# A change to a kernel

A Trainium2 kernel in Tile. Each change is traced through the code before it is run; then its result is given, and at the end why.

## The reference

~~~python
import jax, jax.numpy as jnp
from jax import lax
import numpy as np
D_MODEL = 1024
BATCH = 1
SEQ = 1024
DEPTH = 2
N_MIXERS = 2
NORM_EPS = 1e-5
DILATED_GROUPS = ((128, 1), (512, 4), (2048, 16))
N_GROUPS = len(DILATED_GROUPS)
ATTN_HEADS = 8
HEAD_DIM = D_MODEL // ATTN_HEADS
ATTN_WIDTH = ATTN_HEADS * HEAD_DIM
ATTN_IN = N_GROUPS * 3 * ATTN_WIDTH
ATTN_BLOCK = 128
ROPE_THETA = 10000.0
GLA_HEADS = 4
GLA_KEY_DIM = D_MODEL // 2
GLA_VAL_DIM = D_MODEL
GLA_DK = GLA_KEY_DIM // GLA_HEADS
GLA_DV = GLA_VAL_DIM // GLA_HEADS
GLA_GATE_RANK = 16
GLA_GATE_NORMALIZER = 16.0
GLA_CHUNK = 64
GLA_IN = 2 * GLA_KEY_DIM + 2 * GLA_VAL_DIM + GLA_GATE_RANK
D_FF = 4 * D_MODEL
kernel_name = "hybrid_dilated_attn_gla_sqrelu"
def rmsnorm(x, w):
    xf = x.astype(jnp.float32)
    y = xf * lax.rsqrt(jnp.mean(xf * xf, axis=-1, keepdims=True) + NORM_EPS)
    return (y * w.astype(jnp.float32)).astype(x.dtype)
def rope_tables(seq_len, dim):
    pos = jnp.arange(seq_len, dtype=jnp.float32)
    inv_freq = ROPE_THETA ** (-jnp.arange(0, dim, 2, dtype=jnp.float32) / dim)
    ang = pos[:, None] * inv_freq[None, :]
    return jnp.cos(ang), jnp.sin(ang)
def apply_rope(t, cos, sin):
    tf = t.astype(jnp.float32)
    half = tf.shape[-1] // 2
    t1, t2 = tf[..., :half], tf[..., half:]
    c = cos[None, :, None, :]
    s = sin[None, :, None, :]
    return jnp.concatenate([t1 * c - t2 * s, t2 * c + t1 * s], axis=-1)
def dilated_group_attention(q, k, v, dil, n_back):
    B, S, H, D = q.shape
    L = S // dil
    def to_res(t):
        return t.reshape(B, L, dil, H, D).transpose(0, 2, 3, 1, 4)
    C = min(ATTN_BLOCK, L)
    nb = -(-L // C)
    Lp = nb * C
    K = n_back + C
    qr = jnp.pad(to_res(q), ((0, 0), (0, 0), (0, 0), (0, Lp - L), (0, 0)))
    qr = qr.reshape(B, dil, H, nb, C, D)
    kv_pad = ((0, 0), (0, 0), (0, 0), (n_back, Lp - L), (0, 0))
    kr = jnp.pad(to_res(k), kv_pad)
    vr = jnp.pad(to_res(v), kv_pad)
    idx = jnp.arange(nb)[:, None] * C + jnp.arange(K)[None, :]
    kb = kr[:, :, :, idx, :]
    vb = vr[:, :, :, idx, :]
    s = jnp.einsum('bzhnqd,bzhnkd->bzhnqk', qr, kb)
    qi = jnp.arange(C)[:, None]
    kj = jnp.arange(K)[None, :]
    rel = qi - kj + n_back
    key_idx = jnp.arange(nb)[:, None, None] * C + kj[None] - n_back
    mask = (rel >= 0) & (rel <= n_back) & (key_idx >= 0)
    s = jnp.where(mask, s, -jnp.inf)
    m = jnp.max(s, axis=-1, keepdims=True)
    p = jnp.exp(s - m)
    l = jnp.sum(p, axis=-1)
    o = jnp.einsum('bzhnqk,bzhnkd->bzhnqd', p, vb) / l[..., None]
    lse = m[..., 0] + jnp.log(l)
    o = o.reshape(B, dil, H, Lp, D)[:, :, :, :L]
    o = o.transpose(0, 3, 1, 2, 4).reshape(B, S, H, D)
    lse = lse.reshape(B, dil, H, Lp)[:, :, :, :L]
    lse = lse.transpose(0, 3, 1, 2).reshape(B, S, H)
    return o, lse
def dilated_attention(h, w_in, w_out):
    B, S, _ = h.shape
    qkv = (h @ w_in).reshape(B, S, N_GROUPS, 3, ATTN_HEADS, HEAD_DIM)
    cos, sin = rope_tables(S, HEAD_DIM)
    outs, lses = [], []
    for g, (window, dil) in enumerate(DILATED_GROUPS):
        q = apply_rope(qkv[:, :, g, 0], cos, sin) * (HEAD_DIM ** -0.5)
        k = apply_rope(qkv[:, :, g, 1], cos, sin)
        v = qkv[:, :, g, 2].astype(jnp.float32)
        o_g, lse_g = dilated_group_attention(q, k, v, dil, window // dil)
        outs.append(o_g)
        lses.append(lse_g)
    alpha = jax.nn.softmax(jnp.stack(lses, axis=0), axis=0)
    o = jnp.sum(alpha[..., None] * jnp.stack(outs, axis=0), axis=0)
    return o.reshape(B, S, ATTN_WIDTH).astype(h.dtype) @ w_out
def gla_mixer(h, w_in, w_gate_up, b_gate, norm_w, w_out):
    B, S, _ = h.shape
    nc = S // GLA_CHUNK
    proj = h @ w_in
    s1 = GLA_KEY_DIM
    s2 = 2 * GLA_KEY_DIM
    s3 = s2 + GLA_VAL_DIM
    s4 = s3 + GLA_VAL_DIM
    q, k, v = proj[..., :s1], proj[..., s1:s2], proj[..., s2:s3]
    g_out, gate_lr = proj[..., s3:s4], proj[..., s4:]
    gk = gate_lr @ w_gate_up + b_gate
    log_a = jax.nn.log_sigmoid(gk.astype(jnp.float32)) / GLA_GATE_NORMALIZER
    def chunked(t, d):
        t = t.astype(jnp.float32).reshape(B, nc, GLA_CHUNK, GLA_HEADS, d)
        return t.transpose(0, 3, 1, 2, 4)
    qc = chunked(q, GLA_DK) * (GLA_DK ** -0.5)
    kc = chunked(k, GLA_DK)
    vc = chunked(v, GLA_DV)
    b = jnp.cumsum(chunked(log_a, GLA_DK), axis=-2)
    b_last = b[..., -1:, :]
    q_t = qc * jnp.exp(b)
    k_t = kc * jnp.exp(-b)
    causal = jnp.tril(jnp.ones((GLA_CHUNK, GLA_CHUNK), dtype=bool))
    A = jnp.where(causal, jnp.einsum('bhncd,bhnsd->bhncs', q_t, k_t), 0.0)
    o_intra = jnp.einsum('bhncs,bhnsv->bhncv', A, vc)
    U = jnp.einsum('bhncd,bhncv->bhndv', kc * jnp.exp(b_last - b), vc)
    decay = jnp.exp(b_last[..., 0, :])
    def step(state, inp):
        u, a = inp
        return a[..., None] * state + u, state
    init = jnp.zeros((B, GLA_HEADS, GLA_DK, GLA_DV), jnp.float32)
    _, s_prev = lax.scan(step, init, (jnp.moveaxis(U, 2, 0), jnp.moveaxis(decay, 2, 0)))
    s_prev = jnp.moveaxis(s_prev, 0, 2)
    o = o_intra + jnp.einsum('bhncd,bhndv->bhncv', q_t, s_prev)
    o = o.transpose(0, 2, 3, 1, 4).reshape(B, S, GLA_HEADS, GLA_DV)
    o = rmsnorm(o, norm_w)
    gate = jax.nn.silu(g_out.astype(jnp.float32)).reshape(B, S, GLA_HEADS, GLA_DV)
    o = (o * gate).reshape(B, S, GLA_VAL_DIM).astype(h.dtype)
    return o @ w_out
def sq_relu_mlp(h, w_up, w_down):
    a = jax.nn.relu(h @ w_up)
    return (a * a) @ w_down
def setup_inputs(seed: int = 0) -> dict:
    key = jax.random.key(seed)
    ks = jax.random.split(key, 16)
    n_attn = (DEPTH + 1) // N_MIXERS
    n_gla = DEPTH // N_MIXERS
    def w(k, shape, fan_in):
        return jax.random.normal(k, shape, jnp.float32) * (fan_in ** -0.5)
    def gain(k, shape):
        return 1.0 + 0.02 * jax.random.normal(k, shape, jnp.float32)
    return {
        "x": jax.random.normal(ks[0], (BATCH, SEQ, D_MODEL), jnp.float32),
        "norm_mix_w": gain(ks[1], (DEPTH, D_MODEL)),
        "norm_mlp_w": gain(ks[2], (DEPTH, D_MODEL)),
        "final_norm_w": gain(ks[3], (D_MODEL,)),
        "attn_w_in": w(ks[4], (n_attn, D_MODEL, ATTN_IN), D_MODEL),
        "attn_w_out": w(ks[5], (n_attn, ATTN_WIDTH, D_MODEL), ATTN_WIDTH),
        "gla_w_in": w(ks[6], (n_gla, D_MODEL, GLA_IN), D_MODEL),
        "gla_w_gate_up": w(ks[7], (n_gla, GLA_GATE_RANK, GLA_KEY_DIM), GLA_GATE_RANK),
        "gla_b_gate": 0.02 * jax.random.normal(ks[8], (n_gla, GLA_KEY_DIM), jnp.float32),
        "gla_norm_w": gain(ks[9], (n_gla, GLA_DV)),
        "gla_w_out": w(ks[10], (n_gla, GLA_VAL_DIM, D_MODEL), GLA_VAL_DIM),
        "mlp_w_up": w(ks[11], (DEPTH, D_MODEL, D_FF), D_MODEL),
        "mlp_w_down": w(ks[12], (DEPTH, D_FF, D_MODEL), D_FF),
    }
def reference(x, norm_mix_w, norm_mlp_w, final_norm_w, attn_w_in, attn_w_out,
              gla_w_in, gla_w_gate_up, gla_b_gate, gla_norm_w, gla_w_out,
              mlp_w_up, mlp_w_down):
    for i in range(DEPTH):
        h = rmsnorm(x, norm_mix_w[i])
        j = i // N_MIXERS
        if i % N_MIXERS == 0:
            x = x + dilated_attention(h, attn_w_in[j], attn_w_out[j])
        else:
            x = x + gla_mixer(h, gla_w_in[j], gla_w_gate_up[j], gla_b_gate[j],
                              gla_norm_w[j], gla_w_out[j])
        h = rmsnorm(x, norm_mlp_w[i])
        x = x + sq_relu_mlp(h, mlp_w_up[i], mlp_w_down[i])
    return rmsnorm(x, final_norm_w)
_drawn_inputs = setup_inputs
def setup_inputs(seed=0):
    import zlib
    import numpy as np
    out = dict(_drawn_inputs(seed))
    spreads = {}
    factors = {'norm_mix_w': 2.924,
     'final_norm_w': 9.054,
     'gla_b_gate': 8.0,
     'gla_norm_w': 20.291,
     'norm_mlp_w': 2.728}
    for name, (base, spread) in spreads.items():
        noise = np.random.default_rng([zlib.crc32(name.encode()), seed]).standard_normal(out[name].shape)
        drawn = base * np.exp(spread * noise) if base else spread * noise
        out[name] = __import__('jax').numpy.asarray(drawn.astype(out[name].dtype))
    for name, factor in factors.items():
        out[name] = (out[name] * factor).astype(out[name].dtype)
    return out
~~~

## The kernel

This version passes the check below.

~~~python
import math
from collections import deque
from contextlib import ExitStack
import concourse.bass as bass
import concourse.tile as tile
from concourse import mybir
from concourse._compat import with_exitstack
F32 = mybir.dt.float32
F32R = mybir.dt.float32r
BF16 = mybir.dt.bfloat16
U32 = mybir.dt.uint32
AF = mybir.ActivationFunctionType
OP = mybir.AluOpType
AX = mybir.AxisListType
PSUM = bass.MemoryType.PSUM
DRAM = bass.MemoryType.DRAM
P = 128
D = 1024
S = 1024
NB = S // P
KT = D // P
HEADS = 8
HD = 128
AW = HEADS * HD
NG = 3
FF = 4096
EPS = 1e-5
GH = 4
DK = 128
DV = 256
RANK = 16
CH = 64
GNORM = 16.0
NEG = -1e30
RAW = 4
@with_exitstack
def hybrid_trunk(ctx, tc, x, norm_mix, norm_mlp, norm_fin, a_in, a_out, g_in, g_up, g_b, g_nw,
                 g_out, m_up, m_down, tab, msk, gmask, ident_d, out):
    nc = tc.nc
    pe, act, dve, pool, sp = nc.tensor, nc.scalar, nc.vector, nc.gpsimd, nc.sync
    cst = ctx.enter_context(tc.tile_pool(name="cst", bufs=1))
    wk = ctx.enter_context(tc.tile_pool(name="wk", bufs=1))
    psp = ctx.enter_context(tc.tile_pool(name="psp", bufs=8, space=PSUM))
    drp = ctx.enter_context(tc.tile_pool(name="drp", bufs=1, space=DRAM))
    ctx.enter_context(tc.manual_schedule())
    def h8(shape, dt, name):
        return wk.tile(shape, dt, name=name, tag="h8", bufs=12)
    def k4(shape, dt, name):
        return wk.tile(shape, dt, name=name, tag="k4", bufs=20)
    def t2(shape, dt, name):
        return wk.tile(shape, dt, name=name, tag="t2", bufs=7)
    def r6(shape, name):
        return wk.tile(shape, F32, name=name, tag="r6", bufs=2)
    def sm(shape, name):
        return wk.tile(shape, F32, name=name, tag="sm", bufs=16)
    def bank(name):
        return psp.tile([P, 512], F32, name=name, tag="ps", bufs=8)
    now = [0]
    rate = [1]
    timed = []
    steps = deque()
    def later(n, fn):
        timed.append((now[0] + n, fn))
    def run_due():
        while True:
            due = next((e for e in timed if e[0] <= now[0]), None)
            if due is None:
                return
            timed.remove(due)
            due[1]()
    def tick():
        now[0] += 1
        run_due()
        for _ in range(rate[0]):
            if steps:
                steps.popleft()()
        W.pump()
    def faster(n):
        rate[0] = n
    def settle():
        while timed:
            now[0] += 1
            run_due()
    def drain_steps():
        while steps:
            steps.popleft()()
            now[0] += 1
            run_due()
    class Weights:
        def __init__(self):
            self.slots = []
            self.ndma = 0
            self.nprep = 0
            self.used = 0
            self.freed = 0
            self.limit = 5
            self.second = pool
            self.parts = {}
            self.raws = {}
        def add(self, src):
            self.slots.append(src)
        def dma(self):
            n = self.ndma
            if n < len(self.slots):
                self.ndma += 1
                src = self.slots[n]
                self.raws[n] = wk.tile([P] + list(src.shape[1:]), F32, name="raw", tag="raw", bufs=RAW)
                sp.dma_start(self.raws[n], src)
        def prep(self, eng=pool):
            n = self.nprep
            while self.ndma <= n:
                self.dma()
            src = self.raws.pop(n)
            self.nprep += 1
            hi = k4(list(src.shape), F32R, "whi")
            lo = k4(list(src.shape), F32R, "wlo")
            act.activation(hi, src, AF.Copy)
            eng.tensor_tensor(lo, src, hi.bitcast(F32), op=OP.subtract)
            self.parts[n] = (hi, lo)
        def pump(self):
            while self.ndma < min(self.nprep + RAW, len(self.slots)):
                self.dma()
            n = min(2, len(self.slots) - self.nprep, self.limit - self.nprep + self.freed)
            if n == 2:
                self.prep(dve)
            if n > 0:
                self.prep(self.second)
        def take(self, n):
            while self.nprep < self.used + n:
                self.prep(dve)
            got = [self.parts.pop(i) for i in range(self.used, self.used + n)]
            self.used += n
            return got
        def free(self, n):
            self.freed += n
    W = Weights()
    def cols(w, c0, n, k0=0, nk=KT):
        return w.rearrange("(kt p) c -> p kt c", p=P)[:, k0:k0 + nk, c0:c0 + n]
    def add_wide(w, c0):
        for j in range(4):
            W.add(cols(w, c0, 512, 2 * j, 2))
    def add_two(w, c0, c1):
        W.add(cols(w, c0, 128))
        W.add(cols(w, c1, 128))
    def add_rows(w, k0):
        for k in range(2):
            W.add(w[P * (k0 + k):P * (k0 + k + 1), :])
    a_in, a_out, g_in, g_out = a_in[0], a_out[0], g_in[0], g_out[0]
    def plan_mlp(i):
        up = lambda c: add_two(m_up[i], 256 * c, 256 * c + 128)
        down = lambda c: add_rows(m_down[i], 2 * c)
        nch = FF // 256
        up(0)
        for c in range(nch - 2):
            up(c + 1)
            down(c)
        up(nch - 1)
        down(nch - 2)
        down(nch - 1)
    for quad in range(2):
        for g in range(NG):
            add_wide(a_in, g * 3 * AW + 2 * AW + 512 * quad)
            for h in range(4 * quad, 4 * quad + 4):
                add_two(a_in, g * 3 * AW + HD * h, g * 3 * AW + AW + HD * h)
    for k in range(0, KT, 2):
        add_rows(a_out, k)
    plan_mlp(0)
    for pair in range(2):
        if pair == 1:
            add_two(g_in, 512 + DK * 2, DK * 2)
        add_wide(g_in, 1024 + 512 * pair)
        if pair == 0:
            W.add(cols(g_in, 3072, RANK))
        add_wide(g_in, 2048 + 512 * pair)
        for h in ((0, 1), (3,))[pair]:
            add_two(g_in, 512 + DK * h, DK * h)
    for k in range(0, KT, 2):
        add_rows(g_out, k)
    plan_mlp(1)
    ident = cst.tile([P, P], F32, name="ident")
    masks = cst.tile([P, 384], F32, name="masks")
    def load_norm_w(row):
        t = r6([P, D], "wbc")
        sp.dma_start(t, bass.AP(tensor=row.tensor, offset=row.offset, ap=[[0, P], [1, D]]))
        return t
    def mm3(ps, sh, sl, mh, ml, start, stop):
        pe.matmul(ps, sh, mh, start=start, stop=False)
        pe.matmul(ps, sh, ml, start=False, stop=False)
        pe.matmul(ps, sl, mh, start=False, stop=stop)
    def split(hi, lo, src, on_act=True):
        if on_act:
            act.activation(hi, src, AF.Copy)
        else:
            dve.tensor_copy(hi, src)
        dve.tensor_tensor(lo, src, hi.bitcast(F32), op=OP.subtract)
    def rstd_of(ss, n, scale):
        v = sm([P, n], "v")
        y = sm([P, n], "y")
        t = sm([P, n], "t")
        dve.tensor_scalar(v, ss, scale, EPS, op0=OP.mult, op1=OP.add)
        act.activation(t, v, AF.Ln)
        act.activation(y, t, AF.Exp, scale=-0.5)
        dve.tensor_tensor(t, y, y, op=OP.mult)
        dve.tensor_tensor(t, t, v, op=OP.mult)
        dve.tensor_scalar(t, t, -0.5, 1.5, op0=OP.mult, op1=OP.add)
        dve.tensor_tensor(y, y, t, op=OP.mult)
        return y
    def row_rstd(rows):
        n = len(rows)
        ss = sm([P, n], "ss")
        for i, r in enumerate(rows):
            junk = t2([P, D], BF16, "junk")
            act.activation(junk, r, AF.Square, accum_out=ss[:, i:i + 1])
        return rstd_of(ss, n, 1.0 / D)
    def new_hT():
        return ([h8([P, 2, S], F32R, "hTh") for _ in range(4)],
                [h8([P, 2, S], F32R, "hTl") for _ in range(4)])
    def norm_scale(rows, wbc):
        y = row_rstd(rows)
        xn = []
        for i, r in enumerate(rows):
            t = k4([P, D], F32, "xn")
            dve.scalar_tensor_tensor(t, r, y[:, i:i + 1], wbc, op0=OP.mult, op1=OP.mult)
            xn.append(t)
        return xn
    def transpose_pair(src, hi, lo):
        ps = bank("pT").rearrange("p (k t) -> p k t", k=2)
        for k in range(2):
            for i in range(2):
                pe.transpose(ps[:, k, 128 * i:128 * i + 128], src(k, i), ident)
        split(hi, lo, ps)
    def norm_T(xn, pair, hT):
        for kp in range(4):
            norm_T1(xn, pair, kp, hT)
    def norm_T1(xn, pair, kp, hT):
        transpose_pair(lambda k, i: xn[i][:, 256 * kp + 128 * k:256 * kp + 128 * k + 128],
                       hT[0][kp][:, :, 256 * pair:256 * pair + 256],
                       hT[1][kp][:, :, 256 * pair:256 * pair + 256])
    def mov(hT, kt, half):
        return tuple(t[kt // 2][:, kt % 2, 512 * half:512 * half + 512] for t in hT)
    def stat(hT, kt, lo, step=1):
        return tuple(t[kt // 2][:, kt % 2, lo:lo + (P - 1) * step + 1:step] for t in hT)
    def dense_T(w, hT, half, done, m=P):
        ps = bank("pd")
        for kt in range(KT):
            a, b = mov(hT, kt, half)
            mm3(ps[:m, :], w[0][:, kt, :], w[1][:, kt, :], a, b, kt == 0, kt == KT - 1)
            if kt == 3:
                tick()
        done(ps)
        tick()
    def values(blocks):
        w = W.take(4)
        V = [h8([P, 4, 512], F32, "V") for _ in range(2)]
        dense_wide(w, hT, blocks, lambda n, ps: act.activation(V[n // 4][:, n % 4, :], ps, AF.Copy), True)
        return V
    def dense_wide(w, hT, blocks, done, last=False):
        for n, (lo, step) in enumerate(blocks):
            ps = bank("pd")
            for kt in range(KT):
                a, b = stat(hT, kt, lo, step)
                wh, wl = w[kt // 2]
                mm3(ps, a, b, wh[:, kt % 2, :], wl[:, kt % 2, :], kt == 0, kt == KT - 1)
                if last and n == len(blocks) - 1 and kt % 2:
                    W.free(1)
                if kt == 3:
                    tick()
            done(n, ps)
            tick()
    act.preload_act_table_set("natural_log_exp_and_others")
    x0 = []
    for p in range(NB // 2):
        t = h8([P, 2, D], F32, "x0")
        for i in range(2):
            sp.dma_start(t[:, i, :], x[0, 256 * p + 128 * i:256 * p + 128 * i + 128, :])
        x0.append(t)
        if p == 0:
            wbc = load_norm_w(norm_mix[0])
            sp.dma_start(ident, ident_d)
            for _ in range(RAW):
                W.dma()
    sp.dma_start(masks, msk)
    hT = new_hT()
    V = None
    def first_values():
        w = None
        V = [h8([P, 4, 512], F32, "V") for _ in range(2)]
        xn = [norm_scale([x0[0][:, i, :]], wbc)[0] for i in range(2)]
        for p in range(NB // 2):
            if p == 0:
                for kp in range(4):
                    norm_T1(xn, 0, kp, hT)
                    W.prep(pool if kp % 2 else dve)
                w = W.take(4)
            else:
                norm_T(xn, p, hT)
            if p + 1 < NB // 2:
                xn = norm_scale([x0[p + 1][:, 0, :], x0[p + 1][:, 1, :]], wbc)
            dense_wide(w, hT, [(128 * b, 1) for b in (2 * p, 2 * p + 1)],
                       lambda n, ps, p=p: act.activation(V[p // 2][:, (2 * p + n) % 4, :], ps, AF.Copy),
                       p == NB // 2 - 1)
        return V
    og = [drp.tile([S, NG, HD + 2], F32, name=f"og{h}") for h in range(HEADS)]
    oscr = drp.tile([S, D], F32, name="oscr")
    xscr = drp.tile([S, D], F32, name="xscr")
    def rope(ps, half, g, dst):
        a = t2([P, 512], F32, "ra")
        b = t2([P, 512], F32, "rb")
        sl = slice(512 * half, 512 * half + 512)
        dve.tensor_tensor(a, ps, ctab[:, 0, sl], op=OP.mult)
        dve.tensor_tensor(b[0:64, :], ps[64:128, :], ctab[64:128, 1, sl], op=OP.mult)
        dve.tensor_tensor(b[64:128, :], ps[0:64, :], ctab[0:64, 1, sl], op=OP.mult)
        if g == 0:
            pool.tensor_tensor(dst[:, sl], a, b, op=OP.add)
        else:
            r = 4 if g == 1 else 8
            n = 512 // r
            o = dst.rearrange("p (r m) -> p r m", r=r)[:, :, n * half:n * half + n]
            pool.tensor_tensor(o, a.rearrange("p (m r) -> p r m", r=r),
                               b.rearrange("p (m r) -> p r m", r=r), op=OP.add)
    def blocks_of(g):
        if g == 0:
            return [(128 * b, 1) for b in range(NB)]
        if g == 1:
            return [(r + 512 * b, 4) for r in range(4) for b in range(2)]
        return [(r, 8) for r in range(8)]
    def keys_of(g, b):
        if g == 0:
            return (128 * (b - 1), 2, 0) if b else (0, 1, 128)
        if g == 1:
            return (256 * (b // 2), 2, 0) if b % 2 else (128 * b, 1, 128)
        return (128 * b, 1, 256)
    scale = HD ** -0.5
    def attention_unit(g, h, qT, kT, V):
        st = {}
        def s_step(j):
            ps = bank("pS").rearrange("p (i k) -> p i k", i=2)
            pt = k4([P, 2, 256], F32, "pt")
            if j % 2 == 0:
                st["row"] = t2([P, 4, HD + 2], F32, "orow")
            row = st["row"]
            st[j] = (pt, row)
            for i in range(2):
                b = 2 * j + i
                k0, n, m0 = keys_of(g, b)
                pe.matmul(ps[:, i, :128 * n], qT[:, 128 * b:128 * b + 128], kT[:, k0:k0 + 128 * n],
                          start=True, stop=True)
            for i in range(2):
                b = 2 * j + i
                k0, n, m0 = keys_of(g, b)
                r = 2 * (j % 2) + i
                dve.tensor_tensor_reduce(pt[:, i, :128 * n], ps[:, i, :128 * n], masks[:, m0:m0 + 128 * n],
                                         -scale, 1e38, op0=OP.add, op1=OP.min,
                                         accum_out=row[:, r, HD + 1:HD + 2])
                act.activation(pt[:, i, :128 * n], pt[:, i, :128 * n], AF.Exp, scale=-1.0,
                               bias=row[:, r, HD + 1:HD + 2], accum_out=row[:, r, HD:HD + 1])
        def t_step(j):
            pt, row = st[j]
            ps = bank("pP")
            pT = k4([P, 512], F32, "pT")
            n = 0
            for i in range(2):
                for s in range(keys_of(g, 2 * j + i)[1]):
                    pe.transpose(ps[:, 128 * n:128 * n + 128], pt[:, i, 128 * s:128 * s + 128], ident)
                    n += 1
            act.activation(pT[:, :128 * n], ps[:, :128 * n], AF.Copy)
            st[j] = (pT, row)
        def o_step(j):
            pT, row = st.pop(j)
            if j % 2 == 0:
                st["po"] = bank("pO").rearrange("p (b d) -> p b d", d=HD)
            po = st["po"]
            n = 0
            for i in range(2):
                b = 2 * j + i
                k0, nk, _ = keys_of(g, b)
                for s in range(nk):
                    kb = k0 // 128 + s
                    pe.matmul(po[:, 2 * (j % 2) + i, :], pT[:, 128 * n:128 * n + 128],
                              V[kb // 4][:, kb % 4, HD * (h % 4):HD * (h % 4) + HD],
                              start=(s == 0), stop=(s == nk - 1))
                    n += 1
            if j % 2:
                act.activation(row[:, :, 0:HD], po, AF.Copy)
                to = og[h][:, g, :]
                if g == 0:
                    sp.dma_start(to.rearrange("(b p) c -> p b c", p=P)[:, 2 * j - 2:2 * j + 2, :], row)
                elif g == 1:
                    for n in range(2):
                        sp.dma_start(to.rearrange("(b p r) c -> r p b c", p=P, r=4)[j - 1 + n],
                                     row[:, 2 * n:2 * n + 2, :])
                else:
                    sp.dma_start(to.rearrange("(p r) c -> p r c", r=8)[:, 2 * j - 2:2 * j + 2, :], row)
        return s_step, t_step, o_step
    pipe = deque()
    def push_unit(unit):
        for j in range(4):
            def step(j=j):
                unit[0](j)
                if len(pipe) >= 1:
                    pipe[-1][0][1](pipe[-1][1])
                if len(pipe) >= 2:
                    u, jj = pipe.popleft()
                    u[2](jj)
                pipe.append((unit, j))
            steps.append(step)
    def flush_pipe():
        def a():
            pipe[-1][0][1](pipe[-1][1])
            u, jj = pipe.popleft()
            u[2](jj)
        def b():
            u, jj = pipe.popleft()
            u[2](jj)
        steps.append(a)
        steps.append(b)
    def merge_load(h, half):
        rows = r6([P, 4, NG, HD + 2], "rows")
        sp.dma_start(rows, og[h][512 * half:512 * half + 512].rearrange("(t p) g c -> p t g c", p=P))
        return rows
    def merge_weights(rows):
        d = sm([P, 4, NG], "md")
        e = sm([P, 4, NG], "me")
        z = sm([P, 4], "mz")
        dve.tensor_reduce(z, rows[:, :, :, HD + 1], axis=AX.X, op=OP.min)
        dve.tensor_tensor(d, z.unsqueeze(2).to_broadcast([P, 4, NG]), rows[:, :, :, HD + 1], op=OP.subtract)
        act.activation(e, d, AF.Exp)
        return d, e, z
    def merge(rows, d, e, z):
        dve.tensor_tensor(d, e, rows[:, :, :, HD], op=OP.mult)
        dve.tensor_reduce(z, d, axis=AX.X, op=OP.add)
        dve.reciprocal(z, z)
        dve.tensor_tensor(e, e, z.unsqueeze(2).to_broadcast([P, 4, NG]), op=OP.mult)
        o12 = rows.rearrange("p t g c -> p (t g) c")[:, :, 0:HD]
        dve.tensor_tensor(o12, o12, e.rearrange("p t g -> p (t g)").unsqueeze(2).to_broadcast([P, NG * 4, HD]),
                          op=OP.mult)
        o = t2([P, 4, HD], F32, "om")
        pool.tensor_tensor(o, rows[:, :, 0, 0:HD], rows[:, :, 1, 0:HD], op=OP.add)
        pool.tensor_tensor(o, o, rows[:, :, 2, 0:HD], op=OP.add)
        return o
    def merges(h, done):
        rows, part = {}, {}
        def load(half):
            rows[half] = merge_load(h, half)
        def start(half):
            part[half] = merge_weights(rows[half])
        def finish(half):
            done(h, half, merge(rows.pop(half), *part.pop(half)))
        return load, start, finish
    def push_merges(g, h):
        if g == NG - 1:
            if h % 4 > 1:
                join(h - 2)
            if h % 4 > 0:
                joins[h - 1] = merges(h - 1, merged)
                load = joins[h - 1][0]
                steps.append(lambda: (load(0), load(1)))
    def join(h):
        load, start, finish = joins.pop(h)
        steps.append(lambda: start(0))
        steps.append(lambda: (finish(0), start(1)))
        steps.append(lambda: finish(1))
    joins = {}
    oT1 = {}
    def second(n, kp):
        if (n, kp) not in oT1:
            oT1[n, kp] = (k4([P, 2, 512], F32R, "o1h"), k4([P, 2, 512], F32R, "o1l"))
        return oT1[n, kp]
    def t_half1(p, kp, o):
        hi, lo = second(p // 2, kp)
        sl = slice(256 * (p % 2), 256 * (p % 2) + 256)
        transpose_pair(lambda k, i: o[i][:, 128 * k:128 * k + 128], hi[:, :, sl], lo[:, :, sl])
    def t_head(h, half, o):
        kp, k = divmod(h - 4, 2)
        hi, lo = second(half, kp)
        ps = bank("pT")
        for b in range(4):
            pe.transpose(ps[:, 128 * b:128 * b + 128], o[:, b, :], ident)
        split(hi[:, k, :], lo[:, k, :], ps)
    def merged(h, half, o):
        if h < 4:
            sp.dma_start(oscr[512 * half:512 * half + 512, HD * h:HD * h + HD].rearrange("(b p) c -> p b c", p=P), o)
        else:
            later(4, lambda: t_head(h, half, o))
    def ahead_h8(pairs):
        t = h8([P, 4, 512], F32, "ol")
        sp.dma_start(t, oscr[512 * pairs:512 * pairs + 512, 0:512].rearrange("(b p) c -> p b c", p=P))
        return [t[:, 0:2, :], t[:, 2:4, :]]
    def ahead_k4(p):
        t = k4([P, 2, 512], F32, "ol")
        sp.dma_start(t, oscr[256 * p:256 * p + 256, 0:512].rearrange("(b p) c -> p b c", p=P))
        return t
    for quad in range(2):
        for g in range(NG):
            if quad == 0 and g == 0:
                V = first_values()
                ctab = h8([P, 2, S], F32, "tab")
                sp.dma_start(ctab, tab)
            else:
                V = values(blocks_of(g))
            for h in range(4 * quad, 4 * quad + 4):
                if quad and g == NG - 1 and h == HEADS - 1:
                    ol = ahead_h8(0)
                if quad and g == NG - 1 and h == 5:
                    W.limit = 3
                w = W.take(2)
                qT = k4([P, S], F32, "qT")
                kT = k4([P, S], F32, "kT")
                for i, dst in enumerate((qT, kT)):
                    for half in range(2):
                        dense_T(w[i], hT, half, lambda ps, half=half, dst=dst: rope(ps, half, g, dst))
                    W.free(1)
                unit = attention_unit(g, h, qT, kT, V)
                if quad and g == NG - 1 and h == HEADS - 1:
                    break
                def start(unit=unit, g=g, h=h):
                    push_unit(unit)
                    push_merges(g, h)
                later(2, start)
            if quad == 0 or g < NG - 1:
                settle()
                flush_pipe()
        if quad == 0:
            joins[3] = merges(3, merged)
            join(2)
            load = joins[3][0]
            steps.append(lambda load=load: (load(0), load(1)))
            steps.append(lambda: None)
            steps.append(lambda: None)
            join(3)
    reached = set()
    def drain_to(mark):
        while mark not in reached:
            steps.popleft()()
            now[0] += 1
            run_due()
    def tail(unit):
        before = len(steps)
        push_unit(unit)
        flush_pipe()
        u = [steps.pop() for _ in range(len(steps) - before)][::-1]
        join(HEADS - 3)
        j = [steps.pop() for _ in range(3)][::-1]
        a, b = (merges(h, merged) for h in (HEADS - 2, HEADS - 1))
        steps.extend([
            u[0], j[0], u[1], j[1], u[2], lambda: a[0](0), u[3], j[2], u[4], lambda: None,
            u[5], lambda: None, lambda: None, lambda: b[0](0), lambda: a[1](0), lambda: None,
            lambda: a[2](0), lambda: a[0](1), lambda: None, lambda: b[1](0), lambda: None, lambda: b[2](0),
            lambda: reached.add((0, 0)), lambda: b[0](1), lambda: a[1](1), lambda: None,
            lambda: a[2](1), lambda: None, lambda: b[1](1), lambda: None,
            lambda: b[2](1), lambda: reached.add((0, 1))])
    tail(unit)
    def out_proj(layer, src_x, wbc_row, o):
        oT = ([h8([P, 2, S], F32R, "oTh") for _ in range(2)], [h8([P, 2, S], F32R, "oTl") for _ in range(2)])
        xs = [h8([P, 2, D], F32, "xs") for _ in range(4)]
        def load_x(tb):
            if tb < NB:
                sp.dma_start(xs[tb // 2][:, tb % 2, :], src_x[128 * tb:128 * tb + 128, :])
        load_x(0)
        load_x(1)
        def turn(p):
            if p < 4:
                t = o[p]() if callable(o[p]) else o[p]
                for kp in range(2):
                    transpose_pair(lambda k, i: t[:, i, 256 * kp + 128 * k:256 * kp + 128 * k + 128],
                                   oT[0][kp][:, :, 256 * p:256 * p + 256], oT[1][kp][:, :, 256 * p:256 * p + 256])
        rate[0] = 2 - layer
        W.limit = 4
        W.second = pool if layer else dve
        turn(0)
        w = W.take(4)
        def add_block(tb, lhs, w, n):
            last = tb == NB - 1 and n == 1
            ps = bank("pd")
            for k in range(4):
                a, b = lhs(k)
                wh, wl = w[k]
                mm3(ps, a, b, wh[:, 512 * n:512 * n + 512], wl[:, 512 * n:512 * n + 512], k == 0, k == 3)
                if last:
                    W.free(1)
            xx = xs[tb // 2][:, tb % 2, 512 * n:512 * n + 512]
            dve.tensor_tensor(xx, ps, xx, op=OP.add)
            tick()
        for tb in range(NB):
            if tb % 2 == 0:
                turn(tb // 2 + 1)
                if layer and tb < 4:
                    o.append(ahead_k4(tb // 2 + 2))
                if not layer and tb == 0:
                    o.extend(ahead_h8(1))
            load_x(tb + 2)
            if tb == NB - 2:
                W.limit = 6
            for n in range(2):
                add_block(tb, lambda k: tuple(t[k // 2][:, k % 2, 128 * tb:128 * tb + 128] for t in oT), w, n)
        drain_to((layer, 0))
        W.second = pool
        W.limit = 5
        w = W.take(4)
        wbc = load_norm_w(wbc_row)
        hT = new_hT()
        for tb in range(NB):
            if tb == 2:
                drain_to((layer, 1))
            for n in range(2):
                add_block(tb, lambda k: tuple(t[:, k % 2, 128 * (tb % 4):128 * (tb % 4) + 128]
                                              for t in oT1[tb // 4, k // 2]), w, n)
            if tb % 2:
                norm_after(xs, tb // 2, wbc, hT, 4 if tb < NB - 1 else 3)
        oT1.clear()
        rate[0] = 1
        return xs, hT
    def norm_after(xs, pair, wbc, hT, lag, spill=None):
        xn = norm_scale([xs[pair][:, 0, :], xs[pair][:, 1, :]], wbc)
        if spill is not None:
            sp.dma_start(spill[256 * pair:256 * pair + 256, :].rearrange("(i p) d -> p i d", p=P), xs[pair])
        later(lag, lambda: norm_T(xn, pair, hT))
    def mlp(xs, hT, next_norm, spill, final):
        nch = FF // 256
        aT = {}
        def up(c):
            w = W.take(2)
            aT[c] = [(k4([P, S], F32R, "ah"), k4([P, S], F32R, "al")) for _ in range(2)]
            for half in range(2):
                if half == 1:
                    settle()
                for f in range(2):
                    def done(ps, f=f, half=half):
                        sl = slice(512 * half, 512 * half + 512)
                        r = t2([P, 512], F32, "r")
                        hi, lo = aT[c][f]
                        act.activation(r, ps, AF.Relu)
                        dve.scalar_tensor_tensor(r, ps, 0.0, r, op0=OP.max, op1=OP.mult)
                        act.activation(hi[:, sl], r, AF.Copy)
                        pool.tensor_tensor(lo[:, sl], r, hi[:, sl].bitcast(F32), op=OP.subtract)
                    dense_T(w[f], hT, half, done)
            W.free(2)
        def down(chunks, after=None):
            w = W.take(2 * len(chunks))
            a = [t for c in chunks for t in aT.pop(c)]
            nf = len(a)
            for tb in range(NB):
                for n in range(2):
                    ps = bank("pd")
                    for f in range(nf):
                        hi, lo = (t[:, 128 * tb:128 * tb + 128] for t in a[f])
                        wh, wl = (t[:, 512 * n:512 * n + 512] for t in w[f])
                        mm3(ps, hi, lo, wh, wl, f == 0, f == nf - 1)
                        if tb == NB - 1 and n == 1:
                            W.free(1)
                    xx = xs[tb // 2][:, tb % 2, 512 * n:512 * n + 512]
                    dve.tensor_tensor(xx, ps, xx, op=OP.add)
                    if n or nf > 2:
                        tick()
                    if after is not None:
                        after(tb, n)
        up(0)
        for c in range(nch - 2):
            up(c + 1)
            down([c])
        W.limit = 6
        up(nch - 1)
        W.limit = 5
        wbc = load_norm_w(next_norm)
        if final:
            sums = {}
            def after(tb, n):
                if n == 0:
                    sums[tb] = sm([P, 2], "ss")
                ss = sums[tb]
                r = xs[tb // 2][:, tb % 2, :]
                junk = t2([P, 512], F32, "junk")
                act.activation(junk, r[:, 512 * n:512 * n + 512], AF.Square, accum_out=ss[:, n:n + 1])
                if n == 0:
                    return
                def rest():
                    v = sm([P, 1], "v")
                    dve.tensor_tensor(v, ss[:, 0:1], ss[:, 1:2], op=OP.add)
                    y = rstd_of(v, 1, 1.0 / D)
                    o = k4([P, D], F32, "fin")
                    for j in range(2):
                        sl = slice(512 * j, 512 * j + 512)
                        dve.scalar_tensor_tensor(o[:, sl], r[:, sl], y[:, 0:1], wbc[:, sl], op0=OP.mult, op1=OP.mult)
                        if tb == NB - 1:
                            sp.dma_start(out[0, 128 * tb:128 * tb + 128, sl], o[:, sl])
                    if tb < NB - 1:
                        sp.dma_start(out[0, 128 * tb:128 * tb + 128, :], o)
                later(1, rest)
            down([nch - 2, nch - 1], after)
            settle()
            return None
        hT2 = new_hT()
        def after(tb, n):
            if tb % 2 and n:
                norm_after(xs, tb // 2, wbc, hT2, 4, spill)
        down([nch - 2, nch - 1], after)
        return hT2
    xs, hT = out_proj(0, x[0], norm_mlp[0], ol)
    hT = mlp(xs, hT, norm_mix[1], xscr, False)
    gc = r6([P, 1412], "gc")
    gup, reset, gnw = gc[:RANK, 0:512], gc[:, 512:1024], gc[:, 1024:1280]
    gm, bgate = gc[:, 1280:1408].bitcast(U32), gc[:, 1408:1412]
    sp.dma_start(gm, gmask)
    sp.dma_start(bgate, g_b[0].rearrange("(h p) -> p h", p=P))
    sp.dma_start(gup, g_up[0])
    sp.dma_start(gnw, bass.AP(tensor=g_nw.tensor, offset=g_nw.offset, ap=[[0, P], [1, DV]]))
    zero = cst.tile([P, DV], F32, name="zero")
    pool.memset(zero, 0.0)
    pool.memset(reset, 1.0)
    pool.memset(reset.rearrange("p (c s) -> p c s", s=CH)[:, :, 0:1], 0.0)
    AM = k4([P, NB, P], F32, "AM")
    pool.memset(AM, 0.0)
    nat = [(128 * b, 1) for b in range(NB)]
    lrT = None
    def gla_unit(h, V, G, q_t, k_t, kd, dec):
        st = {"S": {0: zero}}
        hc = DV * (h % 2)
        def a_step(j):
            ps = bank("pA").rearrange("p (b c) -> p b c", c=P)
            for i in range(4):
                b = 4 * j + i
                pe.matmul(ps[:, i, :], k_t[:, 128 * b:128 * b + 128], q_t[:, 128 * b:128 * b + 128],
                          start=True, stop=True)
            dve.copy_predicated(AM[:, 4 * j:4 * j + 4, :], gm[:, None, :].to_broadcast([P, 4, P]), ps)
        def u_step(b):
            cs = [c for c in (2 * b, 2 * b + 1) if c < 2 * NB - 1]
            ps = {c: bank("pU")[:, :DV] for c in cs}
            for c in cs:
                i = c % 2
                pe.matmul(ps[c], kd[64 * i:64 * i + 64, b, :], V[b // 4][64 * i:64 * i + 64, b % 4, hc:hc + DV],
                          start=True, stop=True)
            for c in cs:
                if c % 4 == 0:
                    st["Sb"] = k4([P, 4, DV], F32, "Sb")
                new = st["Sb"][:, c % 4, :]
                dve.scalar_tensor_tensor(new, st["S"][c], dec[:, c:c + 1], ps[c],
                                         op0=OP.mult, op1=OP.add)
                st["S"][c + 1] = new
        def o_step(b):
            po = bank("pO")
            for i in range(2):
                c = 2 * b + i
                pe.matmul(po[64 * i:64 * i + 64, :DV], q_t[:, 64 * c:64 * c + 64], st["S"][c],
                          start=True, stop=False, skip_group_check=True)
            pe.matmul(po[:, :DV], AM[:, b, :], V[b // 4][:, b % 4, hc:hc + DV], start=False, stop=True,
                      skip_group_check=True)
            ss = sm([P, 1], "gss")
            y = t2([P, DV], F32, "gy")
            act.activation(y, po[:, :DV], AF.Square, accum_out=ss)
            def scaled():
                r = rstd_of(ss, 1, 1.0 / DV)
                dve.scalar_tensor_tensor(y, po[:, :DV], r[:, 0:1], G[b // 4][:, b % 4, hc:hc + DV],
                                         op0=OP.mult, op1=OP.mult)
                if h == GH - 1:
                    head3[b] = y
                else:
                    sp.dma_start(oscr[128 * b:128 * b + 128, DV * h:DV * h + DV], y)
            later(1, scaled)
        def start():
            a_step(0)
            a_step(1)
            u_step(0)
        steps.append(start)
        for b in range(NB):
            def s(b=b):
                if h == GH - 1 and b % 2 == 0:
                    head2[b // 2] = load_y(b // 2)
                o_step(b)
                if b + 1 < NB:
                    u_step(b + 1)
            steps.append(s)
            if h == GH - 1 and b in (3, 5):
                steps.append(lambda p=(b - 3) // 2: t_y(p))
        if h == GH - 1:
            steps.append(lambda: reached.add((1, 0)))
            for p in (2, 3):
                steps.append(lambda: None)
                steps.append(lambda p=p: t_y(p))
            steps.append(lambda: reached.add((1, 1)))
    head2, head3 = {}, {}
    def load_y(p):
        t = t2([P, 2, DV], F32, "yl")
        sp.dma_start(t, oscr[256 * p:256 * p + 256, 512:512 + DV].rearrange("(b p) c -> p b c", p=P))
        return t
    def t_y(p):
        t = head2.pop(p)
        t_half1(p, 0, [t[:, i, :] for i in range(2)])
        t_half1(p, 1, [head3.pop(2 * p), head3.pop(2 * p + 1)])
    def gla_out_gates():
        w = W.take(4)
        G = [h8([P, 4, 512], F32, "gG") for _ in range(2)]
        def g_done(n, ps):
            e = t2([P, 512], F32, "ge")
            act.activation(e, ps, AF.Exp, scale=-1.0)
            dve.tensor_scalar(e, e, 1.0, None, op0=OP.add)
            dve.reciprocal(e, e)
            dve.tensor_tensor(e, ps, e, op=OP.mult)
            pool.tensor_tensor(G[n // 4][:, n % 4, :].rearrange("p (h v) -> p h v", v=DV),
                               e.rearrange("p (h v) -> p h v", v=DV),
                               gnw[:, None, :].to_broadcast([P, 2, DV]), op=OP.mult)
        dense_wide(w, hT, nat, g_done, True)
        return G
    def gates(h, half, dec):
        eb = k4([P, 2, 512], F32, "eb")
        ed = t2([P, 512], F32, "ed")
        a = t2([P, 512], F32, "ga")
        m = t2([P, 512], F32, "gmn")
        ch = lambda t: t.rearrange("p (c s) -> p c s", s=CH)
        def first():
            ps = bank("pg")
            pe.matmul(ps, gup[:, DK * h:DK * h + DK], lrT[:RANK, 512 * half:512 * half + 512], start=True, stop=True)
            act.activation(a, ps, AF.Abs, bias=bgate[:, h:h + 1])
            dve.tensor_scalar(m, ps, bgate[:, h:h + 1], 0.0, op0=OP.add, op1=OP.min)
            act.activation(a, a, AF.Exp, scale=-1.0)
            act.activation(a, a, AF.Ln, bias=1.0)
            pool.tensor_tensor(m, m, a, op=OP.subtract)
        def second():
            dve.tensor_tensor_scan(a, reset, m, 0.0, op0=OP.mult, op1=OP.add)
            pool.tensor_tensor(ch(m), ch(a)[:, :, CH - 1:CH].to_broadcast([P, 512 // CH, CH]), ch(a), op=OP.subtract)
            act.activation(eb[:, 0, :], a, AF.Exp, scale=1.0 / GNORM)
            act.activation(eb[:, 1, :], a, AF.Exp, scale=-1.0 / GNORM)
        def third():
            act.activation(ed, m, AF.Exp, scale=1.0 / GNORM)
            dve.tensor_copy(dec[:, 8 * half:8 * half + 8], ch(eb[:, 0, :])[:, :, CH - 1])
        first()
        later(2, second)
        later(3, third)
        return eb[:, 0, :], eb[:, 1, :], ed
    ready = {}
    def start_gates(n):
        if n < 2 * GH:
            h, half = divmod(n, 2)
            if half == 0:
                ready[h] = (sm([P, 16], "dec"), {})
            ready[h][1][half] = gates(h, half, ready[h][0])
    def gla_keys(h):
        dec, got = ready[h]
        w = W.take(2)
        q_t = k4([P, S], F32, "q_t")
        k_t = k4([P, S], F32, "k_t")
        kd = k4([P, NB, DK], F32, "kd")
        for half in range(2):
            sl = slice(512 * half, 512 * half + 512)
            eb, enb, ed = got.pop(half)
            def k_done(ps, sl=sl, half=half):
                kdT = t2([P, 512], F32, "kdT")
                dve.tensor_tensor(kdT, ps, ed, op=OP.mult)
                dve.tensor_tensor(k_t[:, sl], ps, enb, op=OP.mult)
                def kd_T():
                    pk = bank("pk").rearrange("p (b d) -> p b d", d=DK)
                    for i in range(4):
                        pe.transpose(pk[:, i, :], kdT[:, 128 * i:128 * i + 128], ident)
                    act.activation(kd[:, 4 * half:4 * half + 4, :], pk, AF.Copy)
                later(2, kd_T)
            def q_done(ps, sl=sl):
                dve.scalar_tensor_tensor(q_t[:, sl], ps, DK ** -0.5, eb, op0=OP.mult, op1=OP.mult)
            start_gates(2 * h + half + 1)
            dense_T(w[0], hT, half, k_done)
            if h == GH - 1 and half:
                ol.extend(ahead_k4(p) for p in range(2))
            dense_T(w[1], hT, half, q_done)
        W.free(2)
        return q_t, k_t, kd, dec
    ol = []
    V = values(nat)
    w = W.take(1)
    lrT = k4([P, S], F32, "lrT")
    for half in range(2):
        dense_T(w[0], hT, half, lambda ps, half=half: act.activation(
            lrT[:RANK, 512 * half:512 * half + 512], ps[:RANK, :], AF.Copy), m=RANK)
    W.free(1)
    start_gates(0)
    G = gla_out_gates()
    W.limit = 3
    for h in range(2):
        gla_unit(h, V, G, *gla_keys(h))
    keys = gla_keys(2)
    W.limit = 5
    V = values(nat)
    G = gla_out_gates()
    W.limit = 3
    gla_unit(2, V, G, *keys)
    gla_unit(3, V, G, *gla_keys(3))
    W.limit = 5
    xs, hT = out_proj(1, xscr, norm_mlp[1], ol)
    mlp(xs, hT, norm_fin, None, True)
_INS = ["x", "norm_mix_w", "norm_mlp_w", "final_norm_w", "attn_w_in", "attn_w_out", "gla_w_in",
        "gla_w_gate_up", "gla_b_gate", "gla_norm_w", "gla_w_out", "mlp_w_up", "mlp_w_down"]
def _tables():
    import numpy as np
    inv = (10000.0 ** (-np.arange(0, HD, 2, dtype=np.float64) / HD)).astype(np.float32)
    ang = (np.arange(S, dtype=np.float32)[:, None] * inv[None, :]).astype(np.float32)
    cos, sin = np.cos(ang).T, np.sin(ang).T
    tab = np.empty((P, 2, S), np.float32)
    tab[:64, 0], tab[64:, 0] = cos, cos
    tab[:64, 1], tab[64:, 1] = sin, -sin
    q = np.arange(P)[:, None]
    k = np.arange(256)[None, :]
    msk = np.zeros((P, 384), np.float32)
    rel = P + q - k
    msk[:, :256] = np.where((rel >= 0) & (rel <= P), 0.0, NEG)
    m = np.arange(P)[None, :]
    msk[:, 256:] = np.where((m <= q) & ((q - m) % 2 == 0), 0.0, NEG)
    s, c = np.arange(P)[:, None], np.arange(P)[None, :]
    gmask = ((s <= c) & (s // CH == c // CH)).astype(np.uint32)
    return {"tab": tab, "msk": msk, "gmask": gmask, "ident": np.eye(P, dtype=np.float32)}
def kernel(**inputs):
    import numpy as _np
    import concourse.bacc as _bacc
    import concourse.tile as _tile
    from concourse import mybir as _mybir
    from concourse.bass_utils import run_bass_kernel_spmd as _run
    nc = _bacc.Bacc("TRN2", target_bir_lowering=False, num_devices=1, dynamic_dma_scratch_size=1024)
    arrays, args = {}, []
    given = [(n, _np.ascontiguousarray(inputs[n])) for n in _INS] + list(_tables().items())
    for name, a in given:
        arrays[f"in_{name}_dram"] = a
        args.append(nc.dram_tensor(f"in_{name}_dram", a.shape, _mybir.dt.from_np(a.dtype), kind="ExternalInput").ap())
    args.append(nc.dram_tensor("out_0_dram", (1, S, D), F32, kind="ExternalOutput").ap())
    with _tile.TileContext(nc) as tc:
        hybrid_trunk(tc, *args)
    r = _run(nc, [arrays], core_ids=[0])
    return r.results[0]["out_0_dram"]
~~~

## The check

Each version is built for the chip and then run in the instruction-level simulator with its race detector on. The run must end, and the outputs must be finite and agree with the reference within bounds. A version can fail by a data race, a semaphore race, a deadlock, NaN or inf, wrong values, a read of memory that it has not written, or a refusal by the build. The simulator fills memory that was never written with NaN and refuses most reads of bytes that still belong to an earlier tile. Tile gives a tile its slot at its first write; tiles of one tag take their slots in the order in which the code first writes them, while other ready work may be reordered; a deadlock over slots is found when the kernel is built.

## Change 1, to the kernel above

~~~diff
--- before.py
+++ after.py
@@ -501,6 +501,7 @@
             for h in range(4 * quad, 4 * quad + 4):
                 if quad and g == NG - 1 and h == HEADS - 1:
                     ol = ahead_h8(0)
+                    rate[0] = 2
                 if quad and g == NG - 1 and h == 5:
                     W.limit = 3
                 w = W.take(2)
@@ -514,8 +515,16 @@
                 if quad and g == NG - 1 and h == HEADS - 1:
                     break
                 def start(unit=unit, g=g, h=h):
+                    before = len(steps)
                     push_unit(unit)
-                    push_merges(g, h)
+                    if g == NG - 1:
+                        u = [steps.pop() for _ in range(len(steps) - before)][::-1]
+                        push_merges(g, h)
+                        j = [steps.pop() for _ in range(len(steps) - before)][::-1]
+                        for n in range(4):
+                            steps.append(u[n])
+                            if n >= 4 - len(j):
+                                steps.append(j[n + len(j) - 4])
                 later(2, start)
             if quad == 0 or g < NG - 1:
                 settle()
@@ -589,7 +598,7 @@
                 if not layer and tb == 0:
                     o.extend(ahead_h8(1))
             load_x(tb + 2)
-            if tb == NB - 2:
+            if tb == NB - 4:
                 W.limit = 6
             for n in range(2):
                 add_block(tb, lambda k: tuple(t[k // 2][:, k % 2, 128 * tb:128 * tb + 128] for t in oT), w, n)
~~~

### Trace

1. The hunks in order.
 - Hunk 1: `rate[0] = 2` at quad 1, g = 2, h = 7. `tick()` now pops two closures from `steps` per call. Every pool tag those closures use is affected through issue order.
 - Hunk 2: in `start`, for g = 2, the four unit steps and the merge steps are popped from `steps` and pushed back alternately. The tiles concerned include `rows` (r6, 2 slots), `orow`/`om`/`ra`/`rb` (t2, 7), `pt`/`pT`/`qT`/`kT` (k4, 20), `V` (h8, 12) and the PSUM banks (8).
 - Hunk 3: in `out_proj`, `W.limit = 6` moves from tb = 6 to tb = 4, for both layers. It touches k4 and raw.

2. Hunk 2, list handling. `push_unit` adds 4, so `u` has 4 entries. `push_merges` then adds 0, 1, 4, 4 for h%4 = 0, 1, 2, 3. The range length is computed once, before any pop, and `[::-1]` restores the order. With one entry, only n = 3 takes `j[0]`. With four, n takes `j[n]`. With none, the test `n >= 4` never holds. Nothing is lost or duplicated.

3. Is `og[h-1]` fully written before `load(0), load(1)`? With pipe [A2, A3], B's step 0 issues o(A2) and step 1 issues o(A3). The load is always the last `j`, placed after `u[3]`, so all four groups of head h-1 are issued first. The joins for h-2 use rows loaded at the end of the previous list. `finish(1)` precedes the next load, so r6 holds two `rows`. This closes.

4. Are the new step counts drained? A head has 8 ticks and at most 8 steps. `start` fires on tick 2 ahead of the popping, so u0 j0 u1 j1 u2 j2 u3 fall on ticks 2 to 8, and the load goes to tick 1 of the next head. The next `start` comes on tick 2, so no backlog builds.

5. t2, 7 slots. `orow` now lives from u0 to u3 over six ticks. Do rotating slots break? In the old code the second `orow` lives from u2 to the next unit's u1, 7 ticks with about seven `ra`/`rb` tiles, so slots must come from a free pool, and only live counts matter. The peak is two `orow`, two `om` (held by `later(4, ...)`), `ra` and `rb`: 6 of 7.

6. h8 at the turn from quad 0 to quad 1. Live are hT 8, ctab 1, old V 2, new V[0] 1: 12. New `V[1]` is first written at block n = 4, after 9 ticks. Old V[0] must be finished by then. For g = 2, o(0) and o(1) read V[0], and o(1) runs in u3. The backlog is one load (tick 1), then u0 2, j0 3, u1 4, j1 5, u2 6, j2 7, u3 8. Tick 8 precedes the write, so it closes with one tick to spare. Old V[1] ends at the same tick 11 as before.

7. Hunk 1. At h = 7 the list for h = 6 has 8 steps: (u0, start) tick 2, (u1, finish 0) tick 3, (u2, finish 1) tick 4, (u3, load of head 5) tick 5. Head 4's `t_head` calls then come on ticks 7 and 8, taking four k4 tiles. k4 then holds 3 weight pairs = 6, qT/kT 2, pt/pT 2, o1 4: 14. In `tail`, `j[0]` reads head 5's rows, already loaded. `a[0](0)` stands after `u[1]`, which issues head 6's last group. PSUM holds `pO`, one `pd` and the step's own banks, under 8.

8. Hunk 3, layer 0, rate 2. The unit and flush steps end by tick 6. On tick 9 the prepared weights reach 6 pairs = 12, with o1 4; `t_head` at tick 13 adds 2, making 18. After the first four weights are freed, the state matches the old one, since both versions reach six pairs before the last block. This closes.

9. Hunk 3, layer 1, rate 1. Unit 2 has 9 steps and `gla_keys(3)` 8 ticks, so one is left over. Ticks in `out_proj`: leftover 1, start 2, s0..s3 3 to 6, t_y(0) 7, s4 8, s5 9, t_y(1) 10, s6 11, s7 12. The tb = 4, n = 0 tick is tick 9. Live k4 after s5: q_t, kd, AM, two `Sb` (c = 12 has just opened the fourth; the third holds S[12] for o_step(6)), o1 4, four taken weights 8: 17. `ol` is finished by `turn(3)` at tb = 4. The pump then prepares two pairs: 21 tiles for 20 slots. In the old code, at tick 13, q_t, kd, AM and Sb were gone and the count was 16.

10. Does the 21st tile deadlock? It is the second pair's `lo`, written by GpSimd because `W.second = pool if layer else dve`. It waits for a release; the next is the third `Sb`, last read by o_step(6) on TensorE at tick 11. Does that matmul need GpSimd? Its inputs are q_t, AM, V and Sb; the last Sb write is on VectorE in u_step(6), ahead of the pump. PE work before it is the tb = 4 and tb = 5 blocks and t_y(1), whose banks are drained by VectorE and ScalarE. The first pair's VectorE `lo` is tile 19, and the second `hi` is tile 20. None of these queues stalls.

11. The SP queue: the tick 10 pump issues two raw loads, and the second needs the raw slot read by the waiting `lo`. SP stalls there, holding `load_x(7)` and `load_y(3)`. Block tb = 5 uses xs loaded at tb = 3; t_y(1) uses `load_y(1)`. The `gy` of o_step(6) may wait behind `load_y(3)` in t2, but its matmuls come earlier and release Sb. Then GpSimd, raw and SP proceed. No further k4 tile is first written until t_y(2) at tick 15, when 16 + 4 = 20 fit. So the shortage is a stall with no cycle, given that other ready engines' work passes a waiting one. If the build insists on the written order across engines, it would stop here; the printed lines do not settle what `manual_schedule()` does.

12. Values: no arithmetic changes. The moved preparations write tiles of their own, and the merges read the same rows. The rest of layer 1 has the same weight count after `W.free`.

13. Weighing: the riskiest place is the layer 1 pump at tick 9, which asks for 21 k4 tiles. It is answered by o_step(6), which depends on neither GpSimd nor the stalled SP queue. The one-tick margin of V[1] is also met. The forecast is a pass, with a deadlock over k4 as the main alternative.

Verdict before the run: it passes the check (chance of passing: 64 in 100).

### Result

The version passed the check.

## Why change 1 passed

A near version produced NaN or inf:

~~~text
NonfiniteError: og0_103 has 33280 nan elements, 16.666666666666664%
~~~

From that version to this one:

~~~diff
--- before.py
+++ after.py
@@ -523,5 +523,7 @@
                         j = [steps.pop() for _ in range(len(steps) - before)][::-1]
                         for n in range(4):
-                            steps.extend(u[n:n + 1] + j[n:n + 1])
+                            steps.append(u[n])
+                            if n >= 4 - len(j):
+                                steps.append(j[n + len(j) - 4])
                 later(2, start)
             if quad == 0 or g < NG - 1:
~~~

The weak place is the load of head h-1's rows when `push_merges` adds a single entry, at h%4 = 1. That load reads all of `og[h-1]`. Head h-1's second DMA for g = 2 comes only from its `o_step(3)`, and the pipe runs that in u[1] of head h: u[0] issues `o_step(2)`, u[1] issues `o_step(3)`. `if n >= 4 - len(j):` with one entry admits only n = 3, and `j[n + len(j) - 4]` is then `j[0]`, so the load follows u[3] and both DMAs are in program order ahead of it. With four entries the load is `j[3]`, after u[3] in both versions.

The near version's `u[n:n + 1] + j[n:n + 1]` put the single entry after u[0]. Residues 4 to 7 of head 0 were then unwritten: 256 of the 512 rows in one half, times 130 columns, is 33280, and 512 × 3 × 130 = 199680 gives the printed sixth. The dependency that Tile itself draws for such a read goes only to writes already issued; that rule follows from the code and the message together.

The other risk, 21 k4 tiles in layer 1 at tick 9, ended as no deadlock.

On a chip. No chip run of this version is shown, and a pass in the simulator leaves that open.

The trace in hindsight. The forecast was right. Step 3 decided it, with step 2's reading of the one-entry case: the load stands after u[3], while the last write comes in u[1]. That is the place where the near version failed. Recounted: entries 0, 1, 4, 4; h8 at 12, with old V[0] last read on tick 8 and new V[1] written after tick 9; k4 at 17 + 4 = 21 for 20 slots; 16 + 4 = 20 at tick 15. Steps 10 and 11 rested on a guess about how `manual_schedule()` treats a waiting first write; the pass settles that this shortage makes no deadlock, not how long it stalls.

To carry over. When deferred steps are interleaved with a software pipeline, check for each list length that a step reading a DRAM scratch tile is issued after the pipeline step that emits its last write, including the shortest list.
